# A change to a kernel

A Trainium2 kernel in raw Bass. Each change is traced through the code before it is run; then its result is given, and at the end why.

## The inputs

From the reference program:

~~~python
D_MODEL = 2048
BATCH = 1
SEQ = 256
DEPTH = 1
HEAD_DIM = 128
DIL_GROUPS = ((128, 1), (512, 4), (2048, 16))
HEADS_PER_DIL_GROUP = 4
N_HEADS_A = HEADS_PER_DIL_GROUP * len(DIL_GROUPS)
N_HEADS_B = 4
WIDTH_A = N_HEADS_A * HEAD_DIM
WIDTH_B = N_HEADS_B * HEAD_DIM
A_OUT = HEADS_PER_DIL_GROUP * HEAD_DIM
D_IN = 3 * WIDTH_A + 3 * WIDTH_B + 2 * D_MODEL
D_FF = 5632
CONV_WIDTH = 3
PLE_DIM = 256
BLOCK = 128
RMS_EPS = 1e-6
ALIBI_MAX = 8.0
N_Q_HEADS = 16
N_KV_HEADS = 2
HEAD_DIM_2 = 64
Q_PER_KV = N_Q_HEADS // N_KV_HEADS
WINDOW = 128
ATTN_WIDTH = N_Q_HEADS * HEAD_DIM_2
KV_WIDTH = N_KV_HEADS * HEAD_DIM_2
SSM_GROUP = 16
SSM_GROUPS = 32
SSM_WIDTH = SSM_GROUP * SSM_GROUPS
SSM_STATE = 64
DT_MIN = 0.001
DT_MAX = 0.1
IN_COLS = ATTN_WIDTH + 2 * KV_WIDTH + SSM_WIDTH + 2 * D_MODEL
NEG_BIG = -1e30
_drawn_inputs = setup_inputs
def setup_inputs(seed=0):
    out = dict(first_inputs(seed))
    for name, value in second_inputs(seed + 1).items():
        if name != "x":
            out[name + "_2"] = value
    return out
def setup_inputs(seed=0):
    import zlib
    import numpy as np
    out = dict(_drawn_inputs(seed))
    spreads = {}
    factors = {'conv_b': 6.741,
     'attn_norm_g_2': 8.0,
     'b_in_2': 8.0,
     'attn_sinks_2': 8.0,
     'ssm_a_re_2': 64.0,
     'ssm_a_im_2': 64.0,
     'ssm_log_dt_2': 64.0,
     'ssm_b_re_2': 64.0,
     'ssm_b_im_2': 64.0,
     'ssm_c_re_2': 64.0,
     'ssm_c_im_2': 64.0,
     'b_glu_2': 8.0,
     'ffn_norm_g_2': 5.733,
     'conv_b_2': 8.0,
     'final_norm_g_2': 7.775}
    for name, (base, spread) in spreads.items():
        noise = np.random.default_rng([zlib.crc32(name.encode()), seed]).standard_normal(out[name].shape)
        drawn = base * np.exp(spread * noise) if base else spread * noise
        out[name] = __import__('jax').numpy.asarray(drawn.astype(out[name].dtype))
    for name, factor in factors.items():
        out[name] = (out[name] * factor).astype(out[name].dtype)
    return out
~~~

## The kernel

This version passes the check below. Parts that the changes do not touch are left out, as marked.

~~~python
import math
from contextlib import ExitStack
import numpy as np
import concourse.bass as bass
from concourse import mybir
F32 = mybir.dt.float32
F32R = mybir.dt.float32r
I32 = mybir.dt.int32
ALU = mybir.AluOpType
ACT = mybir.ActivationFunctionType
AX = mybir.AxisListType
P = 128
TOK = 256
D = 2048
# ... lines 15 to 29 left out
STATE_TILES, STATE_BLOCK, STATE_RING = 16, 4, 4
# ... lines 31 to 37 left out
at_stack = lambda n: (11, 13)[n] if n < 2 else 4 * n + 7
at_input = lambda n: (10, 14)[n] if n < 2 else at_state(n)
def which(place, count, n):
    return [u for u in range(count) if place(u) == n]
BLK = 384
TAB = {"dist0": (0, BLK), "dist1": (BLK, BLK), "dist2": (2 * BLK, BLK), "penb": (3 * BLK, BLK),
       "distw": (4 * BLK, BLK),
       "tri": (5 * BLK, P), "ident": (5 * BLK + P, P), "ones": (5 * BLK + 2 * P, P)}
TAB_COLS = 5 * BLK + 3 * P
# ... lines 47 to 76 left out
    owner, before, last = [], [], {}
    for st in stages:
        st.piece0, st.group0, st.evac0 = piece, group, done[st.evac]
# ... lines 80 to 88 left out
    for st in stages:
        st.owner, st.before = owner, before
    return piece, group
def build(nc, a, out):
    with ExitStack() as ctx:
        def sb(name, shape, dt=F32, scope=ctx):
            return scope.enter_context(nc.sbuf_tensor(name, shape, dt))
        def sem(name):
            return ctx.enter_context(nc.semaphore(name))
# ... lines 98 to 114 left out
        ssm, ssm_i = sb("ssm", [P, 30, STATE_TILES]), sb("ssm_i", [P, STATE_TILES], I32)
        sb("before_stages", [P, 8])
        half_bias = lambda j: half_b[:, j:j + 1]
        eps, one = small_c[:, 0:1], small_c[:, 1:2]
# ... lines 119 to 126 left out
        def over(kept, *buffers):
            with ExitStack() as scope:
                if kept:
                    sb(f"skip{len(names)}", [P, kept], scope=scope)
                names.append(kept)
                return [sb(*b, scope=scope) for b in buffers]
        names = []
        T = TOK
        proj1, s_buf, pT_buf, small = over(
            0, ("proj1", [P, 80, T]), ("s_buf", [P, 2, 3 * T]), ("pT_buf", [P, 3 * T]),
            ("small", [P, 32]))
        z_b, t_b, l_b, sp_b, lw_b = over(80 * T, *((n, [P, BLK]) for n in ("z_b", "t_b", "l_b", "sp_b", "lw_b")))
        y_hi, y_lo = over(KA * T, ("y_hi", [P, 8, T], F32R), ("y_lo", [P, 8, T], F32R))
        mT, eT, tmp, sg, sq_x = over(
            0, ("mT", [P, DT, T]), ("eT", [P, DT, T]), ("tmp", [P, 2, 4, T]), ("sg", [P, 2, T]), ("sq_x", [P, 6, T]))
        sq_t = tab[:, 0:6 * T].rearrange("p (k t) -> p k t", k=6)
        squares_of = lambda n: sq_t if n else sq_x[:, :, :]
        pooled = lambda n: n - (n > 2)
        sq_slot = lambda n, k: squares_of(n)[:, 2 * k:2 * k + 2, :]
        sq_sum = lambda n: squares_of(n)[:, 4:6, :]
        f_hi, f_lo, gate_y, gate_g, val_y = over(
# ... lines 148 to 158 stand in the diff
        stack, u_raw = over(40 * T, ("stack", [P, 2, 4 * P], F32R), ("u_raw", [P, 2, T]))
        x2_hi, x2_lo, glu_v, glu_g = over(
            PROJ2 * T, ("x2_hi", [P, 16, T], F32R), ("x2_lo", [P, 16, T], F32R), ("glu_v", [P, 4, T]), ("glu_g", [P, 4, T]))
        bank = [ctx.enter_context(nc.psum_tensor(f"bank{i}", [P, 512], F32)) for i in range(2)]
        ps_a = [ctx.enter_context(nc.psum_tensor(f"ps_a{i}", [P, 512], F32)) for i in range(2)]
        ps_t = [ctx.enter_context(nc.psum_tensor(f"ps_t{i}", [P, 512], F32)) for i in range(2)]
        ps_o = ctx.enter_context(nc.psum_tensor("ps_o", [P, 512], F32))
        ps_n = ctx.enter_context(nc.psum_tensor("ps_n", [P, 512], F32))
        x_landed = [sem(f"x_landed{i}") for i in range(4)]
        par_landed, tab_landed, p_landed = sem("par_landed"), sem("tab_landed"), sem("p_landed")
        first_landed, zeros = sem("first_landed"), sem("zeros")
# ... lines 170 to 194 left out
        pad_ready, bc_landed = sem("pad_ready"), [sem(f"bc_landed{i}") for i in range(STATE_RING)]
        turns_ready, rot_ready, out_scaled = sem("turns_ready"), sem("rot_ready"), sem("out_scaled")
# ... lines 197 to 199 left out
        stack_rounded, stack_ready = sem("stack_rounded"), sem("stack_ready")
        v_ready, v_read, x_ready, x_used = sem("v_ready"), sem("v_read"), sem("x_ready"), sem("x_used")
        y_kept, y_act, ple_used = sem("y_kept"), sem("y_act"), sem("ple_used")
        stored = sem("stored")
        def cols(w, kt, x0, step, at=0):
# ... lines 205 to 210 left out
        at = 0
        for name, n in (("mix", 4), ("y1", 2), ("merged", 4), ("ffn", 4), ("ple_in", 1), ("ple_gate", 4),
                        ("mix2", 4), ("ssm_y", 1), ("attn2", 2), ("ssm", 1), ("merged2", 4), ("ffn2", 4)):
# ... lines 214 to 238 left out
        st_branch2 = Stage("branch2", branch2, 2, (x2_hi, x2_lo), lambda j: (split_ready, SPLIT["ssm"] + 1), "dve")
# ... lines 240 to 245 left out
        for st in (st_up, st_gate, st_up2):
# ... lines 247 to 265 left out
        def with_epilogue(eng, st, piece, epilogue, beside=None, carried=None, carry_at=None, ahead=0, late=None):
# ... lines 267 to 280 left out
            bodies(eng, st, body)
            return (lambda: epilogue(st.bodies - 1, n - 1)) if epilogue else None
        block = ctx.enter_context(nc.Block())
        @block.sync
        def _(sp):
            sp.dma_start(par[:, 0:DT], a["params"][:, 0:DT]).then_inc(first_landed, 16)
            for st in stages:
                def states(n):
                    for m in which(lambda m: at_state(m) - 2 if m >= STATE_RING else 6 + m // 2, STATE_TILES, n):
                        if m >= STATE_RING:
# ... lines 291 to 297 stand in the diff
                    for at, (s, j) in enumerate(st.walk(first)):
                        w, _, kt, _ = st.slots[s]
                        q = st.piece0 + i * st.ppb + at
                        k = at % RING
                        n = min(PIECE_KT, kt - j * PIECE_KT)
                        if not (first and st.piece0 + at < RING):
                            sp.wait_ge(lo_ready, q - RING + 1)
                            sp.sem_inc(slots_freed, 1)
                        c0 = j * PIECE_KT * GROUP
                        sp.dma_start(w_raw[:, k, 0:n, :].rearrange("p k n -> p (k n)"),
# ... lines 308 to 310 left out
                        if st is st_in and first and 1 <= at < 4:
                            if at == 1:
                                sp.wait_ge(x_landed[0], 16)
                            sp.dma_start(hT[:, 4 * at:4 * at + 4, :], a["xT"][:, 4 * at:4 * at + 4, :]
                                         ).then_inc(x_landed[at], 16)
                        if st is st_in and first and at == 3:
                            sp.dma_start(par[:, DT:], a["params"][:, DT:]).then_inc(par_landed, 16)
                        if st is st_in and first and at == 5:
                            sp.dma_start(tab[:, :], a["tables"]).then_inc(tab_landed, 16)
                        if st is st_mix and at == 0:
                            sp.dma_start(pT[:, :, :], a["pT"]).then_inc(p_landed, 16)
                bodies(sp, st, body)
            for c in range(4):
                sp.wait_ge(split_ready, at + c + 1)
                sp.dma_start(out[:, 4 * c:4 * c + 4, :], hT[:, 4 * c:4 * c + 4, :]).then_inc(stored, 16)
            sp.wait_ge(stored, 64)
        @block.tensor
        def _(pe):
            def mm(o, l, r, start, stop):
                return pe.matmul(o, l, r, start=start, stop=stop, skip_group_check=True)
            def stream(st, beside=None):
                xh, xl = st.x
                def body(i, first):
                    for at, (s, j) in enumerate(st.walk(first)):
# ... lines 335 to 346 left out
                        if first and s == 0 and st.hi_first is not None:
                            pe.wait_ge(hi_ready, q + 1)
                            for t in range(n):
                                if t % 2 == 0:
                                    pe.wait_ge(x_hi_ready, st.hi_first + 2 * j + t // 2 + 1)
                                for c in range(2):
                                    mm(ps[:, c * TOK:(c + 1) * TOK], w_hi[:, k, t, c * P:(c + 1) * P],
                                       xh[:, x0 + j * PIECE_KT + t, :], j == 0 and t == 0 and c == 0, False)
                            pe.wait_ge(lo_ready, q + 1)
                            for t in range(n):
                                for c in range(2):
                                    mm(ps[:, c * TOK:(c + 1) * TOK], w_lo[:, k, t, c * P:(c + 1) * P],
                                       xh[:, x0 + j * PIECE_KT + t, :], False, False)
                            pe.wait_ge(*st.x_ready(j))
                            for t in range(n):
                                for c in range(2):
                                    last = mm(ps[:, c * TOK:(c + 1) * TOK], w_hi[:, k, t, c * P:(c + 1) * P],
# ... lines 364 to 371 left out
                        for t in range(n):
                            x = x0 + j * PIECE_KT + t
                            for c in range(2):
                                o = ps[:, c * TOK:(c + 1) * TOK]
                                w = w_hi[:, k, t, c * P:(c + 1) * P]
                                mm(o, w, xh[:, x, :], j == 0 and t == 0 and c == 0, False)
                                mm(o, w, xl[:, x, :], False, False)
                        pe.wait_ge(lo_ready, q + 1)
                        for t in range(n):
                            x = x0 + j * PIECE_KT + t
                            for c in range(2):
                                last = mm(ps[:, c * TOK:(c + 1) * TOK], w_lo[:, k, t, c * P:(c + 1) * P],
# ... lines 384 to 388 left out
            def sum_squares(n):
                if n == 0:
                    pe.wait_ge(tab_landed, 16)
                if n == 2:
                    pe.wait_ge(quarters_added, 1)
                    mm(ps_n[:, 0:TOK], ones, eT[:, 0, :], True, False)
                    mm(ps_n[:, 0:TOK], ones, eT[:, 1, :], False, True).then_inc(sum_ready, 1)
                    return
                pe.wait_ge(sq_used, 8 * pooled(n) + 7)
                mm(ps_n[:, 0:TOK], ones, sq_sum(n)[:, 0, :], True, False)
                mm(ps_n[:, 0:TOK], ones, sq_sum(n)[:, 1, :], False, False)
                pe.wait_ge(sq_ready, 8 * pooled(n) + 8)
                mm(ps_n[:, 0:TOK], ones, sq_slot(n, 1)[:, 0, :], False, False)
                mm(ps_n[:, 0:TOK], ones, sq_slot(n, 1)[:, 1, :], False, True).then_inc(sum_ready, 1)
# ... lines 403 to 412 left out
            def mixer_1(n):
# ... lines 414 to 418 left out
                for u in which(at_unit, 8, n):
# ... lines 420 to 423 left out
                    for g in range(3):
                        o = ps_a[g // 2][:, (g % 2) * keys:(g % 2) * keys + keys]
                        last = mm(o, proj1[:, QA + 4 * g + h, qt * P:qt * P + P],
                                  proj1[:, KA + 4 * g + h, 0:keys], g != 1, g != 0)
                    last.then_inc(sc_ready, 1)
                for u in which(lambda u: at_unit(u) + 4, 8, n):
# ... lines 430 to 436 left out
                for u in which(lambda u: at_unit(u) + 6, 8, n):
# ... lines 438 to 441 left out
                    for b in range(3 * (qt + 1)):
                        g, kt = b // (qt + 1), b % (qt + 1)
                        last = mm(ps_o[:, 0:P], proj1[:, VA + 4 * g + h, kt * P:kt * P + P],
# ... lines 445 to 450 left out
                for h in which(lambda h: at_stick(h) + 6, HEADS_B, n):
# ... lines 452 to 457 left out
                    mm(ps_o[:, 0:TOK], v[:, 0:P], t_b[:, 0:TOK], True, False)
                    mm(ps_o[:, P:TOK], v[:, P:TOK], t_b[:, TOK:BLK], False, True).then_inc(ob_ready, 1)
                for h in which(at_stick, HEADS_B, n):
# ... lines 461 to 463 left out
                    mm(ps_a[0][:, 0:TOK], k[:, 0:P], q, True, True)
                    mm(ps_a[0][:, TOK:BLK], k[:, P:TOK], q[:, P:TOK], False, True).then_inc(zb_ready, 1)
                for h in which(lambda h: at_stick(h) + 4, HEADS_B, n):
# ... lines 467 to 469 left out
                    mm(ps_t[0][:, 0:TOK], tri, sp_b[:, 0:TOK], True, False)
                    mm(ps_t[0][:, P:TOK], ones, sp_b[:, TOK:BLK], False, True)
                    mm(ps_t[0][:, TOK:BLK], tri, sp_b[:, TOK:BLK], False, True).then_inc(cum_ready, 1)
            def mixer_2(n):
                if n == 3:
                    sum_squares(4)
                for m in which(at_input, STATE_TILES, n):
                    pe.wait_ge(stack_ready, m + 1)
                    if m >= 2:
                        pe.wait_ge(v_read, m - 1)
                    u = stack[0:96, m % 2, 2 * P:]
                    mm(ps_a[m % 2][:, 0:TOK], stack[0:96, m % 2, 0:P], u, True, True)
                    mm(ps_a[m % 2][:, TOK:], stack[0:96, m % 2, P:2 * P], u, False, True).then_inc(v_ready, 1)
                for m in which(lambda m: at_state(m) + 6, STATE_TILES, n):
                    k = m % STATE_BLOCK
                    if k == 0 and m:
# ... lines 486 to 493 stand in the diff
                        last = pe.transpose(ps_t[0][:, t * P:(t + 1) * P], proj2[:, V2, t * P:(t + 1) * P], ident)
                    last.then_inc(v_turned, 1)
                for h in which(at_head, HEADS_2, n):
                    if h == 0:
                        pe.wait_ge(pad_ready, 1)
                    else:
                        pe.wait_ge(sc_read, 8 + h)
                    pe.wait_ge(biased_ready, 4 + h // 4)
                    j, half = h // (HEADS_2 // KV_2), h % 2
                    q, k = proj2[:, Q2 + h // 2, :], kpad[:, j, half, :]
                    mm(ps_t[0][:, 0:P], q[:, 0:P], k[:, 0:P], True, True)
                    mm(ps_t[0][:, P:BLK], q[:, P:TOK], k, False, True).then_inc(sc_ready, 1)
                for h in which(lambda h: at_head(h) + 5, HEADS_2, n):
                    pe.wait_ge(p_norm, 8 + h + 1)
                    for b in range(3):
                        last = pe.transpose(ps_t[1][:, b * P:(b + 1) * P], s2_buf[:, h % 2, b * P:(b + 1) * P], ident)
                    last.then_inc(p_turned, 1)
                for h in which(lambda h: at_head(h) + 7, HEADS_2, n):
# ... lines 512 to 517 left out
                    mm(ps_n[:, 0:P], vpad[:, j, half, 0, :], pT2_buf[:, 0:P], half == 0, half == 1)
                    mm(ps_n[:, P:TOK], vpad[:, j, half, 0, :], pT2_buf[:, P:2 * P], False, False)
                    last = mm(ps_n[:, P:TOK], vpad[:, j, half, 1, :], pT2_buf[:, 2 * P:BLK], False, half == 1)
                    if half:
                        last.then_inc(o_ready, 1)
            pe.wait_ge(zeros, 1)
            for _ in range(12):
                mm(ps_n[:, 0:TOK], rstd[:, 0:P], rstd[:, :], True, True)
# ... lines 526 to 545 left out
        def _(act):
            def hi(st):
                def piece(i, j, s):
# ... lines 549 to 554 left out
                    act.activation(w_hi[:, k, 0:n, :], w_raw[:, k, 0:n, :], ACT.Copy).then_inc(hi_ready, 1)
# ... lines 556 to 567 left out
            def copy_to(st, dst, norm=None):
                def ep(i, s):
# ... lines 570 to 574 left out
                    act.activation(dst[:, bass.ds(2 * pair, 2), :], ps, ACT.Copy).then_inc(evacuated["act"], 1)
# ... lines 576 to 582 left out
            def root(n):
                act.wait_ge(sum_ready, n + 1)
                act.activation(rstd[:, :], ps_n[:, 0:TOK], ACT.Sqrt, bias=eps[:, 0:1],
                               scale=1.0 / D).then_inc(std_ready, 1)
            def round_up(n, c):
# ... lines 588 to 599 left out
                if gain is None:
                    act.activation(act_hi[:, 4 * c:4 * c + 4, :], hT[:, 4 * c:4 * c + 4, :], ACT.Copy).then_inc(x_hi_ready, 2)
                    return
                for t in range(4 * c, 4 * c + 4):
                    if n == 2 and t == 4 * c + 2:
                        act.wait_ge(resid_ready, 2 * c + 2)
                    last = act.activation(act_hi[:, t, :], hT[:, t, :], ACT.Copy, scale=param(gain, t))
# ... lines 607 to 618 left out
            def open_gates(st):
                def ep(i, s):
# ... lines 621 to 625 left out
                    act.activation(x, x, ACT.Tanh, scale=0.5).then_inc(gates_open, 1)
                return ep
            def add_bias(st):
                def ep(i, s):
# ... lines 630 to 632 left out
                    for c in range(2):
                        x = proj2[:, tile + c, :]
                        if gate:
                            last = act.activation(x, x, ACT.Tanh, scale=0.5, bias=half_bias(tile + c - GATE_AT))
# ... lines 637 to 640 left out
            def mixer_1(n):
                scale = 1.0 / math.sqrt(P)
                for p in which(lambda p: LEAD + 4 + p // 2 if p < 6 else at_stick(0) + LEAD - 1, 8, n):
                    tile = (VA + 2 * p) if p < HEADS_A // 2 else VB + 2 * p - HEADS_A
                    act.wait_ge(v_turned, p + 1)
                    act.activation(proj1[:, tile:tile + 2, :], ps_t[p % 2][:, :].rearrange("p (c t) -> p c t", c=2),
                                   ACT.Copy).then_inc(v_kept, 1)
                for u in which(lambda u: at_unit(u) + LEAD + 1, 8, n):
                    k = 3 * P * (u % 2 + 1)
                    act.wait_ge(s_max, u + 1)
                    act.activation(s_buf[:, u % 2, 0:k], s_buf[:, u % 2, 0:k], ACT.Exp,
                                   bias=small[:, 8 + u % 2:9 + u % 2], scale=scale,
                                   accum_out=small[:, 16 + u % 2:17 + u % 2]).then_inc(p_exp, 1)
                for u in which(lambda u: at_unit(u) + LEAD + 3, 8, n):
                    k = 3 * P * (u % 2 + 1)
                    act.wait_ge(recip_ready, u + 1)
                    act.activation(s_buf[:, u % 2, 0:k], s_buf[:, u % 2, 0:k], ACT.Copy,
                                   scale=small[:, 24 + u % 2:25 + u % 2]).then_inc(p_norm, 1)
                for u in which(lambda u: at_unit(u) + LEAD + 5, 8, n):
                    k = 3 * P * (u % 2 + 1)
                    act.wait_ge(p_turned, u + 1)
                    if k > 512:
                        act.activation(pT_buf[:, 512:k], ps_t[1][:, 0:k - 512], ACT.Copy)
                    act.activation(pT_buf[:, 0:min(k, 512)], ps_t[0][:, 0:min(k, 512)], ACT.Copy).then_inc(pt_kept, 1)
                for u in which(lambda u: at_unit(u) + LEAD + 7, 8, n):
                    act.wait_ge(o_ready, u + 1)
                    act.activation(proj1[:, QA + u // 2, (u % 2) * P:(u % 2) * P + P], ps_o[:, 0:P],
                                   ACT.Copy).then_inc(o_kept, 1)
                for h in which(lambda h: at_stick(h) + LEAD + 6, HEADS_B, n):
                    act.wait_ge(ob_ready, h + 1)
                    act.activation(proj1[:, QB + h, :], ps_o[:, 0:TOK], ACT.Copy).then_inc(ob_kept, 1)
                for h in which(lambda h: at_stick(h) + LEAD + 1, HEADS_B, n):
                    act.wait_ge(zb_abs, h + 1)
                    act.activation(l_b[:, :], t_b[:, :], ACT.Exp, scale=-1.0)
                    act.drain()
                    act.activation(l_b[:, :], l_b[:, :], ACT.Ln, bias=one[:, 0:1]).then_inc(zb_log, 1)
                for h in which(lambda h: at_stick(h) + LEAD + 5, HEADS_B, n):
                    act.wait_ge(lw_ready, h + 1)
                    act.activation(t_b[:, :], lw_b[:, :], ACT.Exp).then_inc(w_ready, 1)
            def mixer_2(n, last_ple):
# ... lines 681 to 689 left out
                for m in which(at_fetch, STATE_TILES, n):
                    act.wait_ge(biased_ready, m // 8 + 1)
                    if m >= 2:
                        act.wait_ge(stack_ready, m - 1)
                    rows = slice(32 * (m % STATE_BLOCK), 32 * (m % STATE_BLOCK) + 32)
                    for j in range(3):
                        act.dma_start(u_raw[32 * j:32 * j + 32, m % 2, :], proj2[rows, U2 + m // STATE_BLOCK, :]
                                      ).then_inc(u_landed[m % 2], 16)
                for m in which(at_stack, STATE_TILES, n):
# ... lines 699 to 706 stand in the diff
                    if m == 0:
                        act.wait_ge(turns_ready, 1)
                    act.wait_ge(rot_ready, m + 1)
                    act.activation(rot[:, m % 2, NEG_SIN, :], rot[:, m % 2, SIN, :], ACT.Copy,
# ... lines 711 to 725 stand in the diff
                    o = 16 * (h % 2)
                    act.activation(small2[:, o + 4:o + 6], small2[:, o:o + 2], ACT.Exp, bias=param("attn_sinks_2", h))
                    act.activation(b[:, 0:P], b[:, 0:P], ACT.Exp, bias=small2[:, o:o + 1], scale=HD_2 ** -0.5,
                                   accum_out=small2[:, o + 2:o + 3])
                    act.activation(b[:, P:BLK], b[:, P:BLK], ACT.Exp, bias=small2[:, o + 1:o + 2], scale=HD_2 ** -0.5,
                                   accum_out=small2[:, o + 3:o + 4]).then_inc(p_exp, 1)
                for h in which(lambda h: at_head(h) + LEAD + 6, HEADS_2, n):
                    act.wait_ge(p_turned, 8 + h + 1)
                    act.activation(pT2_buf, ps_t[1][:, 0:BLK], ACT.Copy).then_inc(pt_kept, 1)
                for h in which(lambda h: at_head(h) + LEAD + 3, HEADS_2, n):
                    b, o = s2_buf[:, h % 2, :], 16 * (h % 2)
                    act.wait_ge(recip_ready, 8 + h + 1)
                    act.activation(b[:, 0:P], b[:, 0:P], ACT.Copy, scale=small2[:, o + 10:o + 11])
                    act.activation(b[:, P:BLK], b[:, P:BLK], ACT.Copy, scale=small2[:, o + 11:o + 12]).then_inc(p_norm, 1)
                for h in which(lambda h: at_head(h) + LEAD + 8, HEADS_2, n):
                    if h % 2:
                        act.wait_ge(o_ready, 8 + h // 2 + 1)
                        act.activation(proj2[:, Q2 + h // 2, :], ps_n[:, 0:TOK], ACT.Copy).then_inc(o_kept, 1)
# ... lines 744 to 768 left out
            def beside_up(piece):
                if piece in (5, 7):
                    round_up(2, (piece - 1) // 2)
                if piece in (7, 8):
                    for c in (2 * piece - 14, 2 * piece - 13):
                        x = slice(4 * c, 4 * c + 4)
# ... lines 775 to 808 left out
            y = proj2[:, U2:U2 + 4, :]
# ... lines 810 to 828 left out
        def _(dve):
            def lo(st):
                def piece(i, j, s):
# ... lines 832 to 835 left out
                    dve.tensor_tensor(w_lo[:, k, 0:n, :], w_raw[:, k, 0:n, :], w_hi[:, k, 0:n, :].bitcast(F32),
                                      ALU.subtract).then_inc(lo_ready, 1)
# ... lines 838 to 845 left out
            def split(src, hi, lo):
                dve.tensor_copy(hi, src)
                dve.drain()
                return dve.tensor_tensor(lo, src, hi.bitcast(F32), ALU.subtract)
# ... lines 850 to 854 left out
            def round_off(n, c):
                dve.wait_ge(x_hi_ready, {0: 0, 2: 8, 3: 16, 4: 24, 5: 32}[n] + 2 * c + 2)
                gain = {0: "g_mix_pre", 2: "g_ffn_pre", 3: None, 4: "attn_norm_g_2", 5: "ffn_norm_g_2"}[n]
                if gain is None:
                    x = slice(4 * c, 4 * c + 4)
                    dve.tensor_tensor(act_lo[:, x, :], hT[:, x, :], act_hi[:, x, :].bitcast(F32),
                                      ALU.subtract).then_inc(split_ready, 1)
# ... lines 862 to 875 left out
            def normed(src, n, c, parts=1):
                k = 4 // parts
                over = rstd[:, :].unsqueeze(1).to_broadcast([P, k, TOK])
                for at in range(0, 4, k):
# ... lines 880 to 883 left out
                    dve.tensor_tensor(hT[:, x, :], hT[:, x, :], t, ALU.add).then_inc(resid_ready, k // 2)
# ... lines 885 to 892 left out
            def mixer_1(n):
                scale = 1.0 / math.sqrt(P)
                for u in which(lambda u: at_unit(u) + LEAD, 8, n):
# ... lines 896 to 912 left out
                    dve.tensor_scalar(small[:, 8 + u % 2:9 + u % 2], m, -scale, None, ALU.mult).then_inc(s_max, 1)
# ... lines 914 to 916 left out
                for h in which(lambda h: at_stick(h) + LEAD, HEADS_B, n):
                    dve.wait_ge(zb_ready, h + 1)
                    dve.scalar_tensor_tensor(out=z_b[:, :], in0=ps_a[0][:, 0:BLK], scalar=scale,
                                             in1=table("penb"), op0=ALU.mult, op1=ALU.add)
# ... lines 921 to 923 left out
                for h in which(lambda h: at_stick(h) + LEAD + 2, HEADS_B, n):
                    dve.wait_ge(zb_log, h + 1)
                    dve.scalar_tensor_tensor(out=sp_b[:, :], in0=z_b[:, :], scalar=0.0, in1=l_b[:, :],
                                             op0=ALU.max, op1=ALU.add).then_inc(sp_ready, 1)
                for h in which(lambda h: at_stick(h) + LEAD + 4, HEADS_B, n):
                    dve.wait_ge(cum_ready, h + 1)
                    dve.tensor_tensor(lw_b[:, :], z_b[:, :], ps_t[0][:, 0:BLK], ALU.subtract).then_inc(lw_ready, 1)
            MAG, ZR, ZI, NZR, NZI, POW = 1, 5, 6, 7, 8, 14
            def discretize(part):
                DT_, TH, CO, SI, A0, A1, A2, A3 = 0, 2, 3, 4, 9, 10, 11, 12
                v = lambda i: ssm[:, i, :]
                are, aim, ldt = (par[:, PAR[n][0]:PAR[n][0] + STATE_TILES]
# ... lines 936 to 945 left out
                def exp(o, x):
# ... lines 947 to 951 left out
                    stt(r, n, -0.693359375, r, ALU.mult, ALU.add)
                    stt(r, n, 2.12194440e-4, r, ALU.mult, ALU.add)
                    ts(p, r, 1.0 / 5040, None, ALU.mult)
                    for k in (720, 120, 24, 6, 2, 1):
                        stt(p, p, 1.0 / k, r, ALU.add, ALU.mult)
                    ts(p, p, 1.0, None, ALU.add)
                    ts(ssm_i[:, :], n, 127.0, float(1 << 23), ALU.add, ALU.mult)
# ... lines 959 to 964 left out
                if part == 1:
# ... lines 966 to 968 left out
                    for part in (6.28125, 1.9350051879882812e-3, 3.019916050e-7):
                        stt(v(TH), v(A0), -part, v(TH), ALU.mult, ALU.add)
                    ts(v(TH), v(TH), 0.5, None, ALU.mult)
                    tt(v(A0), v(TH), v(TH), ALU.mult)
                    for o, first in ((A1, 2), (A2, 1)):
# ... lines 974 to 976 left out
                        for n in range(top - 2, first - 1, -2):
                            if n >= 2:
                                stt(v(o), v(o), sign(n) / math.factorial(n), v(A0), ALU.add, ALU.mult)
                        if first == 2:
                            stt(v(o), v(o), 1.0, v(TH), ALU.add, ALU.mult)
                        else:
                            ts(v(o), v(o), 1.0, None, ALU.add)
                    stt(v(SI), v(A1), 2.0, v(A2), ALU.mult, ALU.mult)
                    tt(v(A3), v(A1), v(A1), ALU.mult)
                    ts(v(CO), v(A3), -2.0, 1.0, ALU.mult, ALU.add)
                if part == 2:
# ... lines 988 to 990 left out
                    for k in range(7):
# ... lines 992 to 994 left out
                        tt(v(POW + 2 * k + 2), v(A0), v(A1), ALU.subtract)
                        stt(v(POW + 2 * k + 3), c, 2.0, s, ALU.mult, ALU.mult)
                if part == 3:
                    tt(v(A0), v(MAG), v(CO), ALU.mult)
                    ts(v(A0), v(A0), -1.0, None, ALU.add)
# ... lines 1000 to 1002 left out
                    tt(v(A2), v(A2), v(A3), ALU.add)
# ... lines 1004 to 1007 left out
                    tt(v(ZR), v(ZR), v(A3), ALU.add)
# ... lines 1009 to 1011 left out
                    tt(v(ZI), v(ZI), v(A3), ALU.subtract)
# ... lines 1013 to 1015 left out
            def turn_tables(half):
                if half == 0:
                    dve.memset(turns[:, COS, :, :, 0:1], 1.0)
                    dve.memset(turns[:, SIN, :, :, 0:1], 0.0)
                    dve.drain()
                for e in (2 * half, 2 * half + 1):
                    d = 1 << e
                    pc, ps = (ssm[:, POW + 2 * e + i:POW + 2 * e + i + 9:8, :].unsqueeze(3)
                              .to_broadcast([P, 2, STATE_TILES, d]) for i in range(2))
                    c, s = turns[:, COS, :, :, 0:d], turns[:, SIN, :, :, 0:d]
                    t = [pr[:, i, 0:32 * d].rearrange("p (a n t) -> p a n t", a=2, t=d) for i in range(4)]
# ... lines 1027 to 1031 left out
                    dve.tensor_tensor(turns[:, COS, :, :, d:2 * d], t[0], t[1], ALU.subtract)
                    last = dve.tensor_tensor(turns[:, SIN, :, :, d:2 * d], t[2], t[3], ALU.add)
                    if e < 3:
                        dve.drain()
                if half:
                    last.then_inc(turns_ready, 1)
            def mixer_2(n):
                if n < 4:
                    round_off(4, n)
                if n == 2:
                    last_ple()
                    dve.drain()
                if n == 7:
# ... lines 1045 to 1055 stand in the diff
                for b in which(lambda b: at_state(STATE_BLOCK * b + 3) + LEAD + 6, 4, n):
                    dve.wait_ge(x_used, STATE_BLOCK * b + 4)
                    u = proj2[:, U2 + b, :]
                    dve.scalar_tensor_tensor(out=u, in0=u, scalar=param("ssm_d_2", b), in1=ps_o[:, 0:TOK],
                                             op0=ALU.mult, op1=ALU.add).then_inc(y_kept, 1)
                if n == 6:
                    dve.memset(kpad[:, :, :, :], 0.0)
                    dve.memset(vpad[:, :, :, :, :], 0.0)
                if n == at_head(0) - 3:
                    dve.wait_ge(biased_ready, 3)
                    for j in range(KV_2):
                        for half in range(2):
                            r, s = slice(HD_2 * half, HD_2 * half + HD_2), slice(HD_2 * j, HD_2 * j + HD_2)
                            dve.tensor_copy(kpad[r, j, half, :], proj2[s, K2, :])
# ... lines 1070 to 1072 left out
                if n == at_head(0) + 1:
                    dve.drain()
                    for j in range(KV_2):
                        for half in range(2):
                            r, s = slice(HD_2 * half, HD_2 * half + HD_2), slice(HD_2 * j, HD_2 * j + HD_2)
                            last = dve.tensor_copy(vpad[:, j, half, :, r], vtok[:, :, s])
                    last.then_inc(pad_ready, 1)
                for h in which(lambda h: at_head(h) + LEAD, HEADS_2, n):
                    o = 16 * (h % 2)
                    slope = 2.0 ** (-8.0 * (h + 1) / HEADS_2)
                    b = s2_buf[:, h % 2, :]
# ... lines 1084 to 1086 left out
                    dve.scalar_tensor_tensor(out=b, in0=table("distw"), scalar=-slope * HD_2 ** 0.5, in1=ps_t[0][:, 0:BLK],
                                             op0=ALU.mult, op1=ALU.add).then_inc(sc_read, 1)
                    dve.drain()
                    dve.tensor_reduce(small2[:, o + 6:o + 7], b[:, 0:P], AX.X, ALU.max)
                    dve.tensor_reduce(small2[:, o + 7:o + 8], b[:, P:BLK], AX.X, ALU.max)
                    dve.drain()
                    dve.tensor_scalar(small2[:, o:o + 2], small2[:, o + 6:o + 8], sinks[:, h:h + 1], -HD_2 ** -0.5,
                                      ALU.max, ALU.mult).then_inc(s_max, 1)
                for h in which(lambda h: at_head(h) + LEAD + 2, HEADS_2, n):
                    o = 16 * (h % 2)
                    dve.wait_ge(p_exp, 8 + h + 1)
                    dve.tensor_tensor(small2[:, o + 8:o + 10], small2[:, o + 2:o + 4], small2[:, o + 4:o + 6], ALU.add)
                    dve.drain()
                    dve.reciprocal(small2[:, o + 10:o + 12], small2[:, o + 8:o + 10]).then_inc(recip_ready, 1)
            def state_tile(n, step):
                sin_cos, cos_neg = rot[:, n % 2, SIN:COS + 1, :], rot[:, n % 2, COS:NEG_SIN + 1, :]
                if step == 0:
# ... lines 1104 to 1108 left out
                    dve.tensor_tensor(pr[:, 0:2, :], re, cos_neg, ALU.mult)
                    dve.tensor_tensor(pr[:, 2:4, :], im, sin_cos, ALU.mult).then_inc(v_read, 1)
                    dve.drain()
                    dve.tensor_tensor(vrot[:, :, :], pr[:, 0:2, :], pr[:, 2:4, :], ALU.add)
                if step == 1:
# ... lines 1114 to 1116 left out
                    for i, to in enumerate((STATE_RE, STATE_IM)):
                        last = dve.tensor_tensor_scan(scn[:, to, :], ssm[:, MAG, n:n + 1].to_broadcast([P, TOK]),
                                                      vrot[:, i, :], 0.0, ALU.mult, ALU.add)
                    last.then_inc(scans_ready, 1)
                if step == 2:
                    dve.drain()
                    dve.tensor_tensor(pr[:, 0:2, :], scn[:, :, :], sin_cos, ALU.mult)
                    dve.drain()
                    if n >= 2:
                        dve.wait_ge(x_used, n - 1)
                    dve.tensor_tensor(xs[:, n % 2, 0, :], pr[:, STATE_RE, :], pr[:, STATE_IM, :], ALU.subtract).then_inc(x_ready, 1)
            def gated_sum(st, proj, gate0, gate1, open_gate, opened):
                n_pair = len(st.slots) // 2
                def ep(i, s):
# ... lines 1131 to 1137 left out
                    dve.scalar_tensor_tensor(out=g, in0=g, scalar=1.0, in1=ps, op0=ALU.add, op1=ALU.mult
                                             ).then_inc(evacuated["dve"], 1)
                    if s % 2:
                        dve.drain()
                        dve.tensor_tensor(g0, g0, g1, ALU.add)
# ... lines 1143 to 1146 left out
                        last = dve.scalar_tensor_tensor(out=lo, in0=g0, scalar=0.5, in1=hi.bitcast(F32),
                                                        op0=ALU.mult, op1=ALU.subtract)
# ... lines 1149 to 1151 left out
            def conv(dst, ps, w, b, tile, half_tiles):
                for c in range(2):
                    x, y = ps[:, c * TOK:(c + 1) * TOK], dst[:, c, :]
                    dve.tensor_scalar(y, x, param_at(w, 2 * half_tiles + tile + c), param_at(b, tile + c), ALU.mult, ALU.add)
                for back in (1, 2):
                    dve.drain()
                    for c in range(2):
                        x, y = ps[:, c * TOK:(c + 1) * TOK - back], dst[:, c, back:]
                        last = dve.scalar_tensor_tensor(out=y, in0=x, scalar=param_at(w, (2 - back) * half_tiles + tile + c),
                                                        in1=y, op0=ALU.mult, op1=ALU.add)
                return last
            def scaled_pairs(st, at):
                def ep(i, s):
                    whole(st, i, s)
                    t = ORDER_2[at + s]
                    dve.tensor_tensor(proj2[:, t:t + 2, :], bank_of(st, i, s)[:, :].rearrange("p (c t) -> p c t", c=2),
# ... lines 1168 to 1193 left out
            def add_to_residual(st):
                def ep(i, s):
                    whole(st, i, s)
                    h = hT[:, bass.ds((i * len(st.slots) + s) * 2, 2), :]
                    dve.tensor_tensor(h, h, bank_of(st, i, s)[:, :].rearrange("p (c t) -> p c t", c=2),
                                      ALU.add).then_inc(evacuated["dve"], 1)
                return ep
            def ple(i, s):
# ... lines 1202 to 1206 left out
                dve.tensor_tensor(h, h, sg[:, :, :], ALU.add).then_inc(ple_used, 1)
            dve.memset(rstd[:, :], 0.0).then_inc(zeros, 1)
# ... lines 1209 to 1238 left out
            def beside_up(piece):
# ... lines 1240 to 1245 left out
                if piece in (8, 9):
                    c = 2 * (piece - 8)
                    dve.wait_ge(quarter_squared, c + 2)
                    dve.tensor_tensor(eT[:, 4 * c:4 * c + 4, :], eT[:, 4 * c:4 * c + 4, :],
                                      eT[:, 4 * c + 4:4 * c + 8, :], ALU.add)
                    dve.drain()
                if piece == 9:
                    dve.tensor_tensor(eT[:, 0:4, :], eT[:, 0:4, :], eT[:, 8:12, :], ALU.add)
                    dve.drain()
                    dve.tensor_tensor(eT[:, 0:2, :], eT[:, 0:2, :], eT[:, 2:4, :], ALU.add).then_inc(quarters_added, 1)
# ... lines 1256 to 1292 left out
            split(proj2[:, U2:U2 + 4, :], x2_hi[:, 8:12, :], x2_lo[:, 8:12, :]).then_inc(split_ready, 1)
            def beside_glu(piece):
                if piece in (1, 3):
# ... lines 1296 to 1298 left out
                    split(proj2[:, Q2 + 4 * c:Q2 + 4 * c + 4, :], x2_hi[:, 4 * c:4 * c + 4, :],
# ... lines 1300 to 1308 left out
            last = stream(st_branch2, gated_sum(st_branch2, proj2, GATE_AT, GATE_SSM, biased_ready, 23), None, last)
# ... lines 1310 to 1329 left out
        def _(pool):
            def add_squares(n, then=None):
                for j in range(7):
# ... lines 1333 to 1335 left out
                    else:
                        pool.wait_ge(sq_used, 8 * pooled(n) + j)
                        pool.tensor_tensor(sq_sum(n), sq_sum(n), sq_slot(n, j % 2), ALU.add).then_inc(sq_used, 1)
# ... lines 1339 to 1344 left out
            def rotations(n):
                both = [P, 2, 16, 16]
                fine_sin, fine_cos = (turns[:, i, 0, n, :].unsqueeze(1).unsqueeze(1).to_broadcast(both) for i in (SIN, COS))
                coarse = turns[:, :, 1, n, :].unsqueeze(3).to_broadcast(both)
                sin_cos, t = rot[:, n % 2, SIN:COS + 1, :], turn_t[:, :, :]
                pool.drain()
                pool.tensor_tensor(sin_cos.rearrange("p i (a b) -> p i a b", b=16), coarse, fine_cos, ALU.mult)
                pool.tensor_tensor(t.rearrange("p i (a b) -> p i a b", b=16), coarse, fine_sin, ALU.mult)
                pool.drain()
                s, c = rot[:, n % 2, SIN, :], rot[:, n % 2, COS, :]
# ... lines 1355 to 1364 stand in the diff
                pool.tensor_tensor(turn_t[:, :, :], scn[:, :, :], rot[:, n % 2, COS:NEG_SIN + 1, :], ALU.mult)
                pool.drain()
                if n >= 2:
                    pool.wait_ge(x_used, n - 1)
                pool.tensor_tensor(xs[:, n % 2, 1, :], turn_t[:, STATE_IM, :], turn_t[:, STATE_RE, :], ALU.subtract).then_inc(x_im_ready, 1)
            def add_gained(n, src, gain, st):
                def scale(j):
                    pool.wait_ge(evacuated["act"], st.evac0 + j + 1)
                    for t in (2 * j, 2 * j + 1):
                        last = pool.tensor_scalar(src[:, t, :], src[:, t, :], param(gain, t), None, ALU.mult)
                    last.then_inc(gained, 1)
                add_squares(n, scale)
            add_squares(0)
# ... lines 1378 to 1388 stand in the diff
            for n in (5, 6):
                add_squares(n)
def tables():
    t = np.zeros((P, TAB_COLS), np.float32)
    q = np.concatenate([np.arange(P)[:, None] + np.zeros((1, P), int), P + np.arange(P)[:, None] + np.zeros((1, TOK), int)], 1)
    k = np.concatenate([np.arange(P), np.arange(TOK)])[None, :]
    d = q - k
    def put(name, v):
        at, n = TAB[name]
        t[:, at:at + n] = v
    for g, dil in enumerate(DILATIONS):
        put(f"dist{g}", np.where((d >= 0) & (d % dil == 0) & (d <= P * dil), d, -NEG))
    put("distw", np.where((d >= 0) & (d < P), d, -NEG))
    key = np.concatenate([np.zeros(TOK, int), np.full(P, P)])[None, :] + np.arange(P)[:, None]
    qry = np.concatenate([np.arange(TOK), P + np.arange(P)])[None, :]
    put("penb", np.where(key < qry, 0, NEG))
    put("tri", np.arange(P)[:, None] >= np.arange(P)[None, :])
    put("ident", np.eye(P))
    put("ones", 1)
    return t
def params(v):
    t = np.zeros((P, PAR_COLS), np.float32)
    def put(name, x, rows=1):
        at, n = PAR[name]
        t[:, at:at + n] = np.asarray(x).reshape(rows * n // rows, P).T
    for name in PAR:
        if name == "attn_sinks_2":
            at, n = PAR[name]
            t[:, at:at + n] = np.asarray(v[name]).reshape(1, n)
        elif name == "ssm_log_dt_2":
            put(name, np.repeat(np.asarray(v[name]).reshape(-1), HD_2))
        else:
# ... lines 1421 to 1434 stand in the diff
    return np.ascontiguousarray(w.reshape(rows // P, P, n // GROUP, GROUP).transpose(2, 1, 0, 3)).reshape(
        n // GROUP * P, rows // P * GROUP)
WEIGHTS = ["w_in", "w_branch_a", "w_branch_b", "w_out", "w_up", "w_down", "w_ple_in", "w_ple_gate",
           "w_in_2", "w_glu_2", "w_branch_attn_2", "w_branch_ssm_2", "w_out_2", "w_up_2", "w_down_2"]
def kernel(**inputs):
    import concourse.bacc as bacc
    from concourse.bass_utils import run_bass_kernel_spmd
    def turned(x, tiles):
        return np.ascontiguousarray(np.asarray(x).reshape(TOK, tiles, P).transpose(2, 1, 0))
    arrays = {"xT": turned(inputs["x"], DT), "pT": turned(inputs["p"], 2), "tables": tables(),
              "params": params(inputs), "bc_pad": padded(inputs)}
    for name in WEIGHTS:
        arrays[name] = grouped(np.asarray(inputs[name])[0])
# ... lines 1448 to 1454 left out
    return np.ascontiguousarray(got.transpose(2, 1, 0)).reshape(1, TOK, D)
~~~

## The check

Each version is built for the chip and then run in the instruction-level simulator with its race detector on. The run must end, and the outputs must be finite and agree with the reference within bounds. A version can fail by a data race, a semaphore race, a deadlock, NaN or inf, wrong values, a read of memory that it has not written, or a refusal by the build. The simulator fills memory that was never written with NaN and refuses most reads of bytes that still belong to an earlier tile.

## Change 1, to the kernel above

~~~diff
--- before.py
+++ after.py
@@ -148,11 +148,11 @@
             0, ("f_hi", [P, FT, T], F32R), ("f_lo", [P, FT, T], F32R), ("gate_y", [P, 2, T]), ("gate_g", [P, 2, T]),
             ("val_y", [P, 2, T]))
         p_hi, p_lo = over(2 * FT * T, ("p_hi", [P, 2, T], F32R), ("p_lo", [P, 2, T], F32R))
-        proj2, kpad, vpad, s2_buf, small2, bc_pad, cz, rot, turns, vrot, scn, xs, pr, cz_t = over(
+        proj2, kpad, vpad, s2_buf, small2, bc_pad, cz, rot, turns, vrot, scn, xs, pr, c_part = over(
             0, ("proj2", [P, PROJ2, T]), ("kpad", [P, KV_2, 2, T]), ("vpad", [P, KV_2, 2, 2, P]),
-            ("s2_buf", [P, 2, BLK]), ("small2", [P, 32]), ("bc_pad", [P, STATE_RING, 4, P]), ("cz", [P, 2, 2, P]),
+            ("s2_buf", [P, 2, BLK]), ("small2", [P, 32]), ("bc_pad", [P, STATE_RING, 2 * P + 64]), ("cz", [P, 4, 2, P]),
             ("rot", [P, 2, 3, T]), ("turns", [P, 2, 2, STATE_TILES, 16]), ("vrot", [P, 2, T]), ("scn", [P, 2, T]), ("xs", [P, 2, 2, T]),
-            ("pr", [P, 4, T]), ("cz_t", [P, 2, 2, P]))
+            ("pr", [P, 4, T]), ("c_part", [P, 2, 2, 64]))
         pT2_buf = tab[:, 0:BLK]
         vtok = tab[:, 2 * BLK:2 * BLK + T].rearrange("p (k c) -> p k c", k=2)
         turn_t = tab[:, 2 * BLK + T:2 * BLK + 3 * T].rearrange("p (k t) -> p k t", k=2)
@@ -291,7 +291,7 @@
                             sp.wait_ge(x_used, m - STATE_RING + 1)
                         else:
                             sp.wait_ge(ple_used, 8)
-                        sp.dma_start(bc_pad[:, m % STATE_RING, :, :], a["bc_pad"][:, m, :, :]
+                        sp.dma_start(bc_pad[:, m % STATE_RING, :], a["bc_pad"][:, m, :]
                                      ).then_inc(bc_landed[m % STATE_RING], 16)
                 def body(i, first, st=st):
                     at_row = [col(i) if isinstance(i, int) else sp.snap(col(i)) for _, col, _, _ in st.slots]
@@ -486,8 +486,8 @@
                         pe.wait_ge(y_kept, m // STATE_BLOCK)
                     pe.wait_ge(x_ready, m + 1)
                     pe.wait_ge(x_im_ready, m + 1)
-                    mm(ps_o[:, 0:TOK], cz[:, m % 2, 0, :], xs[:, m % 2, 0, :], k == 0, False)
-                    mm(ps_o[:, 0:TOK], cz[:, m % 2, 1, :], xs[:, m % 2, 1, :], False, k == 3).then_inc(x_used, 1)
+                    mm(ps_o[:, 0:TOK], cz[:, k, 0, :], xs[:, m % 2, 0, :], k == 0, False)
+                    mm(ps_o[:, 0:TOK], cz[:, k, 1, :], xs[:, m % 2, 1, :], False, k == 3).then_inc(x_used, 1)
                 if n == at_head(0) - 4:
                     pe.wait_ge(biased_ready, 3)
                     for t in range(2):
@@ -699,8 +699,7 @@
                     act.wait_ge(bc_landed[m % STATE_RING], 16 * (m // STATE_RING + 1))
                     if m >= 2:
                         act.wait_ge(v_ready, m - 1)
-                    act.activation(stack[0:96, m % 2, 0:2 * P].rearrange("p (i s) -> p i s", i=2),
-                                   bc_pad[0:96, m % STATE_RING, 0:2, :], ACT.Copy)
+                    act.activation(stack[0:96, m % 2, 0:2 * P], bc_pad[0:96, m % STATE_RING, 0:2 * P], ACT.Copy)
                     act.wait_ge(u_landed[m % 2], 48 * (m // 2 + 1))
                     act.activation(stack[0:96, m % 2, 2 * P:], u_raw[0:96, m % 2, :], ACT.Copy).then_inc(stack_rounded, 1)
                 for m in which(lambda m: at_state(m) + LEAD - 1, STATE_TILES, n):
@@ -711,15 +710,10 @@
                                    scale=-1.0).then_inc(negated, 1)
                     act.wait_ge(bc_landed[m % STATE_RING], 16 * (m // STATE_RING + 1))
                     if m >= 2:
-                        act.wait_ge(x_used, m - 1)
-                    if m >= 2:
                         act.wait_ge(x_im_ready, m - 1)
-                    col = lambda i: ssm[:, i, m:m + 1]
-                    c_re, c_im = bc_pad[:, m % STATE_RING, 2, :], bc_pad[:, m % STATE_RING, 3, :]
-                    act.activation(cz[:, m % 2, 0, :], c_re, ACT.Copy, scale=col(5))
-                    act.activation(cz[:, m % 2, 1, :], c_re, ACT.Copy, scale=col(8))
-                    act.activation(cz_t[:, m % 2, 0, :], c_im, ACT.Copy, scale=col(6))
-                    act.activation(cz_t[:, m % 2, 1, :], c_im, ACT.Copy, scale=col(5)).then_inc(out_scaled, 1)
+                    c = bc_pad[:, m % STATE_RING, 2 * P:]
+                    act.activation(c_part[:, m % 2, 0, :], c, ACT.Copy, scale=ssm[:, 5, m:m + 1])
+                    act.activation(c_part[:, m % 2, 1, :], c, ACT.Copy, scale=ssm[:, 8, m:m + 1]).then_inc(out_scaled, 1)
                 for h in which(lambda h: at_head(h) + LEAD + 1, HEADS_2, n):
                     act.wait_ge(s_max, 8 + h + 1)
                     b = s2_buf[:, h % 2, :]
@@ -1045,11 +1039,6 @@
                     root(4)
                 if n in (4, 5):
                     turn_tables(n - 4)
-                for m in which(at_stack, STATE_TILES, n):
-                    dve.wait_ge(stack_rounded, m + 1)
-                    b, u = stack[64:96, m % 2, 0:2 * P].rearrange("p (i s) -> p i s", i=2), stack[32:64, m % 2, 2 * P:]
-                    dve.tensor_tensor(b, bc_pad[64:96, m % STATE_RING, 0:2, :], b.bitcast(F32), ALU.subtract)
-                    dve.tensor_tensor(u, u_raw[32:64, m % 2, :], u.bitcast(F32), ALU.subtract).then_inc(stack_ready, 1)
                 for step in range(3):
                     for m in which(lambda m: at_state(m) + LEAD + step, STATE_TILES, n):
                         state_tile(m, step)
@@ -1355,10 +1344,14 @@
                 pool.tensor_tensor(c, c, t[:, SIN, :], ALU.subtract)
                 pool.tensor_tensor(s, s, t[:, COS, :], ALU.add).then_inc(rot_ready, 1)
             def imaginary(n):
-                z0, z1 = cz[:, n % 2, 0, :], cz[:, n % 2, 1, :]
+                k = n % STATE_BLOCK
+                z0, z1 = (cz[:, k, i, 32 * k:32 * k + 32] for i in range(2))
+                by_re, by_im = c_part[:, n % 2, 0, :], c_part[:, n % 2, 1, :]
+                if n >= STATE_BLOCK:
+                    pool.wait_ge(x_used, n - STATE_BLOCK + 1)
                 pool.wait_ge(out_scaled, n + 1)
-                pool.tensor_tensor(z0, z0, cz_t[:, n % 2, 0, :], ALU.subtract)
-                pool.tensor_tensor(z1, z1, cz_t[:, n % 2, 1, :], ALU.subtract)
+                pool.tensor_tensor(z0, by_re[:, 0:32], by_im[:, 32:64], ALU.add)
+                pool.tensor_tensor(z1, by_im[:, 0:32], by_re[:, 32:64], ALU.subtract)
                 pool.wait_ge(negated, n + 1)
                 pool.wait_ge(scans_ready, n + 1)
                 pool.drain()
@@ -1378,11 +1371,21 @@
             add_gained(1, mT, "g_mix_post", st_out)
             add_gained(3, m2T, "g_ffn_post", st_down)
             add_squares(4)
+            def low_halves(n):
+                pool.wait_ge(stack_rounded, n + 1)
+                b, u = stack[64:96, n % 2, 0:2 * P], stack[32:64, n % 2, 2 * P:]
+                pool.drain()
+                pool.tensor_tensor(b, bc_pad[64:96, n % STATE_RING, 0:2 * P], b.bitcast(F32), ALU.subtract)
+                pool.drain()
+                pool.tensor_tensor(u, u_raw[32:64, n % 2, :], u.bitcast(F32), ALU.subtract).then_inc(stack_ready, 1)
+                pool.drain()
+            pool.memset(cz[:, :, :, :], 0.0)
             pool.wait_ge(turns_ready, 1)
             for n in range(STATE_TILES):
                 if n >= 2:
                     pool.wait_ge(x_ready, n - 1)
                 rotations(n)
+                low_halves(n)
                 if n:
                     imaginary(n - 1)
             imaginary(STATE_TILES - 1)
@@ -1421,14 +1424,14 @@
             put(name, v[name])
     return t
 def padded(v):
-    bc = np.zeros((P, STATE_TILES, 4, P), np.float32)
+    bc = np.zeros((P, STATE_TILES, 2 * P + 64), np.float32)
     for i, part in enumerate(("re", "im")):
         vb, vc = np.asarray(v[f"ssm_b_{part}_2"])[0], np.asarray(v[f"ssm_c_{part}_2"])[0]
         for g in range(32):
-            ch, st = slice(16 * (g % 8), 16 * (g % 8) + 16), slice(64 * (g % 2), 64 * (g % 2) + 64)
+            ch, st = 16 * (g % 2), 64 * (g % 2)
             for j in range(3):
-                bc[32 * j + 16 * (g % 2):32 * j + 16 * (g % 2) + 16, g // 2, i, st] = vb[g].T
-            bc[st, g // 2, 2 + i, ch] = vc[g].T
+                bc[32 * j + ch:32 * j + ch + 16, g // 2, i * P + st:i * P + st + 64] = vb[g].T
+            bc[st:st + 64, g // 2, 2 * P + 32 * i + ch:2 * P + 32 * i + ch + 16] = vc[g].T
     return bc
 def grouped(w):
     rows, n = w.shape
~~~

### Trace

1. Hunks, in order.
 - Buffers: `bc_pad` becomes [4, 320], `cz` [4, 2, 128], and `cz_t` becomes `c_part` [2, 2, 64].
 - SP: the `bc_pad` DMA takes one slot of 320 columns.
 - PE: `cz` is indexed by `k = m % 4`.
 - ACT stack copy: flat 256 columns.
 - ACT scaling: two 64-wide products into `c_part`, the `x_used` wait dropped.
 - DVE: the low-half block is removed.
 - Pool `imaginary`: writes 32 columns of `cz`, with a new `x_used` wait.
 - Pool: `low_halves` and a `memset` of `cz` are added.
 - Host `padded`: new layout.

2. Space. In floats per partition, the old sizes were 2048 + 512 + 512 = 3072 and the new are 1280 + 1024 + 256 = 2560. The group shrinks by 512, so space closes.

3. Overlays. With `PROJ2` = 46 (8 + 1 + 1 + 4 + 32 tiles, inferred from widths), `proj2` ends at 11776, `bc_pad` occupies 14624..15904, `cz` ..16928, `rot` ..18464, `turns` ..19488, `vrot` ..20000, `scn` ..20512, `xs` ..21536, `pr` ..22560 and `c_part` ..22816. Do these meet live data? `f_lo` (11264..22528) and `p_hi` (22528..23040) lie underneath. The DMA waits `ple_used` 8, after the PLE matmuls. `c_part` is written after `bc_landed`, hence also after it. `x2_lo[8:12]` (17920..18944) covers `rot` and `turns`, but that split reads the finished `U2`, downstream of `y_kept` and of every `x_used`. All users of the shifted buffers precede that.

4. The new early writer is `pool.memset(cz[:, :, :, :], 0.0)`. It stands after `add_gained(3, ...)`, whose waits cover every `evacuated["act"]` of `st_down`, and after `add_squares(4)`. The PE's last reads of `f_lo` come before those evacuations. Layer 1's other overlay, `proj1`, is long dead. The memset is ordered.

5. Does `cz` hold defined values when the PE reads all 128 columns? The memset fills all four slots and `rotations(0)` begins with `pool.drain()`. The first `imaginary` then writes columns 32k..32k+31. `x_im_ready`, incremented later on Pool after a drain, carries both to the PE. Slot k always uses the same columns, so stale blocks cannot appear: tiles 0, 4, 8 and 12 all write columns 0..31.

6. `cz` reuse. For n = 4 Pool waits `x_used` >= 1, the increment of tile 0's second matmul. For n = 15 it waits 12, tile 11. The slot is free each time. PE matmuls complete in program order, so the count stands for both reads.

7. `c_part` reuse. ACT at m = 2 waits `x_im_ready` >= 1, so tile 0's Pool reads are finished; at m = 15 it waits 14, tile 13. The dropped `x_used` wait protected ACT's writes to `cz`, which no longer exist. Pool reads after `out_scaled >= n + 1`, incremented on ACT's second product. ACT is a strict FIFO by the Trainium skill's PSUM page, and its second copy finishes after the first. Closed.

8. Arithmetic. Formerly z0 = re·ZR − im·ZI and z1 = re·NZI − im·ZR. Now `by_re` = [re·ZR, im·ZR] and `by_im` = [re·NZI, im·NZI]. z0 = re·ZR + im·NZI and z1 = re·NZI − im·ZR. These are equal given NZI = −ZI, as the name states.

9. Layout. The old channel was 16·(g % 8) = 32·(m % 4) + 16·(g % 2) for m = g // 2. The new one is 16·(g % 2) inside a block placed at 32k. For g = 5: m = 2, old 80, new 64 + 16 = 80. B at `i * P + st` inside 256 columns equals the old [i, st]. C imaginary sits at 256 + 32 + ch, which is `c[:, 32:64]`. Partitions of the other group stay zero from `np.zeros`.

10. `low_halves` operands: rows 64:96 and 32:64, each instruction with matching start partitions, all in SBUF, so Pool's lack of a PSUM port does not matter. Output is `stack` in F32R, as DVE wrote it. The `b` write is drained before `u`, whose completion increments `stack_ready`. Both are therefore visible at m + 1.

11. Waits that went with the removed DVE block. DVE's `stack_rounded` wait served only that block; `state_tile` depends on the PE's v product. `u_raw` reuse: ACT at fetch m waits `stack_ready >= m - 1`, tile m−2, now from Pool. `bc_pad` reuse: SP's `x_used` for tile m−4 follows the PE's wait on Pool's `stack_ready`, and `x_im_ready` covers the C half. `stack` reuse: `v_ready >= m - 1`. All hold, and each semaphore keeps a single incrementing engine.

12. Could Pool's new order deadlock? The order is rot0, low0, rot1, low1, imag0, wait `x_ready` 1, rot2, low2, imag1. `low_halves(k)` now sits behind tile k−2's DVE step 2 and `imaginary(k-2)`. `at_state`, `at_fetch` and `LEAD` are left out. `at_stack` steps by four, suggesting the same for `at_state`. The PE waits for `stack_ready` k+1 at `at_state(k)`, whereas DVE's needed piece is `at_state(k-2) + LEAD + 2`, or `at_state(k) + LEAD - 6`. Existing pairs (`at_unit(u) + 4` against `LEAD + 3`) let ACT run LEAD − 1 pieces past the PE. The need is within that.

13. The opposite side: ACT blocked at stack m = 4m + 7 waits PE input m−2, hence low(m−2), hence tile m−4's `negated` at `at_state(m-4) + LEAD - 1` and DVE two or three pieces later. That is 16 pieces earlier than tile m's, so ACT would have passed it unless the offset plus `LEAD` were about 20. `at_input` 10 and 14 suggest an offset near 10. For m = 4, low2 needs tile 0 only.

14. imag(m) behind low(m+1): the PE needs `x_im_ready` at `at_state(m) + 6`, and ACT's `at_stack(m+1)` = 4m + 11 is about that piece. For m = 15 no low follows. `rot_ready` for m+1 behind low(m) needs stack m at 4m + 7, before `at_state(m+1) + LEAD - 1`. No cycle appears.

15. Forecast: the riskiest new access is Pool's in-place low-half write of `stack`, closed by `stack_rounded` before it and `stack_ready` after it. The remaining risk is the slot schedule in unseen constants and any build rule on Pool's F32R output. The version is expected to pass.

Verdict before the run: it passes the check (chance of passing: 82 in 100).

### Result

The version passed the check. It also gave the right result on a Trainium2 chip.

## Why change 1 passed

A near version failed with a data race:

~~~text
RaceCondition: Serialization hazard (Pool instruction with Q7 core 4 reading SBUF partitions 64-79 then Pool instruction with Q7 core 0 reading SBUF partitions 64-79): the earlier instruction is Pool instruction #70 and engine Pool is only synchronized with Pool instructions through #68 when the current instruction issues; two Q7 cores both reading, or both writing, the same 16 SBUF partitions at the same time can corrupt data and hang the Pool engine (seen on trn2 hardware). Make the Pool engine wait for the earlier instruction's completion before it issues the current one.
Earlier instruction:
[cut]
~~~

From that version to this one:

~~~diff
--- before.py
+++ after.py
@@ -1375,6 +1375,9 @@
                 pool.wait_ge(stack_rounded, n + 1)
                 b, u = stack[64:96, n % 2, 0:2 * P], stack[32:64, n % 2, 2 * P:]
+                pool.drain()
                 pool.tensor_tensor(b, bc_pad[64:96, n % STATE_RING, 0:2 * P], b.bitcast(F32), ALU.subtract)
+                pool.drain()
                 pool.tensor_tensor(u, u_raw[32:64, n % 2, :], u.bitcast(F32), ALU.subtract).then_inc(stack_ready, 1)
+                pool.drain()
             pool.memset(cz[:, :, :, :], 0.0)
             pool.wait_ge(turns_ready, 1)
~~~

The easiest place to break was the move of the low halves to Pool. `rotations` ends with full-width `tensor_tensor` instructions that start at partition 0, so Q7 core 4 serves partitions 64-79. `low_halves` then reads `bc_pad[64:96, ...]` and `stack[64:96, ...]`. Cores are counted from the operand's start, so core 0 serves 64-79.

The deciding rule comes from the message: two Q7 cores both reading, or both writing, the same 16 partitions at once can corrupt data and hang Pool. The GPSIMD page supplies the reason for the overlap: consecutive Pool instructions are not a barrier between cores.

The near version lacked the three added `pool.drain()` lines. Its message has core 4, then core 0, reading 64-79, with instruction #70 not waited for. The pair is likely the last add of `rotations`, which increments `rot_ready`, and the `b` subtract. The first drain orders that pair.

The last drain separates the 32:64 and 64:96 instructions from the full-width `z0` write that opens `imaginary`, where core 2 would serve 32-47. The middle drain separates `b` from `u`, whose partitions are disjoint, so this rule does not need it. Removing only one drain was not run.

In the kernel before the change these subtracts ran on DVE, so the core overlap could not arise.

The trace in hindsight. The forecast was right, but the trace never tested the risk that the near version failed on. Step 10 came closest: it noted the drain between `b` and `u`, but not which Q7 cores serve 64:96 next to the full-width neighbours. Step 15 is false where it says the `stack` write is "closed by `stack_rounded` before it and `stack_ready` after it". Those order ACT and PE; the drains order Pool's own cores. The recounted sizes, offsets and semaphore values hold. Steps 12 to 14 rested on the left-out `at_state`, `at_fetch` and `LEAD`, and step 3 inferred `PROJ2`. The run settles that this schedule does not deadlock and that the build accepts Pool's F32R output.

To carry over. When work on a partition slice such as `[64:96]` moves to Pool, count the Q7 cores from each operand's start partition. Then check that a drain or a wait separates it from Pool neighbours, before and after, that reach the same 16 partitions from another start.
